# A change to a kernel

A Trainium2 kernel in Tile. Each change is traced through the code before it is run; then its result is given, and at the end why.

## The inputs

From the reference program:

~~~python
D_MODEL = 1024
BATCH = 1
SEQ = 512
DEPTH = 2
N_MIXERS = 2
NORM_EPS = 1e-6
D_RNN = 128 * round(4 * D_MODEL / (3 * 128))
LRU_BLOCKS = 16
LRU_BLOCK = D_RNN // LRU_BLOCKS
LRU_C = 8.0
CONV_WIDTH = 4
FOX_HEADS = 16
FOX_HEAD_DIM = D_MODEL // FOX_HEADS
QUERY_BLOCK = 128
PEER_HEADS = 8
PEER_KEYS = 128
PEER_EXPERTS = PEER_KEYS * PEER_KEYS
PEER_TOPK = 16
PEER_QDIM = 256
PEER_HALF = PEER_QDIM // 2
TOKEN_CHUNK = 128
kernel_name = 'hybrid_rglru_fox_peer_adaln'
~~~

The reference program's inputs, by name, type and shape:

~~~text
x: float32 [1, 512, 1024]
c: float32 [1, 1024]
l0_mix_norm_g: float32 [1024]
l0_mix_mod_w: float32 [1024, 3072]
l0_mix_mod_b: float32 [3072]
l0_lru_in_w: float32 [1024, 2816]
l0_lru_conv_w: float32 [4, 1408]
l0_lru_conv_b: float32 [1408]
l0_lru_ra_w: float32 [16, 88, 88]
l0_lru_ra_b: float32 [1408]
l0_lru_ri_w: float32 [16, 88, 88]
l0_lru_ri_b: float32 [1408]
l0_lru_lambda: float32 [1408]
l0_lru_out_w: float32 [1408, 1024]
l0_ffn_norm_g: float32 [1024]
l0_ffn_mod_w: float32 [1024, 3072]
l0_ffn_mod_b: float32 [3072]
l0_peer_q_w: float32 [1024, 2048]
l0_peer_subkey1: float32 [8, 128, 128]
l0_peer_subkey2: float32 [8, 128, 128]
l0_peer_u: float32 [16384, 1024]
l0_peer_v: float32 [16384, 1024]
l1_mix_norm_g: float32 [1024]
l1_mix_mod_w: float32 [1024, 3072]
l1_mix_mod_b: float32 [3072]
l1_fox_in_w: float32 [1024, 4112]
l1_fox_f_b: float32 [16]
l1_fox_q_norm_g: float32 [64]
l1_fox_k_norm_g: float32 [64]
l1_fox_out_w: float32 [1024, 1024]
l1_ffn_norm_g: float32 [1024]
l1_ffn_mod_w: float32 [1024, 3072]
l1_ffn_mod_b: float32 [3072]
l1_peer_q_w: float32 [1024, 2048]
l1_peer_subkey1: float32 [8, 128, 128]
l1_peer_subkey2: float32 [8, 128, 128]
l1_peer_u: float32 [16384, 1024]
l1_peer_v: float32 [16384, 1024]
~~~

## The kernel

This version passes the check below. Parts that the changes do not touch are left out, as marked.

~~~python
import itertools
import concourse.bass as bass
import concourse.tile as tile
from concourse import mybir
F32 = mybir.dt.float32
F32R = mybir.dt.float32r
BF = mybir.dt.bfloat16
F16 = mybir.dt.float16
I32 = mybir.dt.int32
U32 = mybir.dt.uint32
AF = mybir.ActivationFunctionType
OP = mybir.AluOpType
AX = mybir.AxisListType
PSUM = bass.MemoryType.PSUM
S = 512
D = 1024
TC = S // 128
KD = D // 128
DR = 1408
NR = DR // 128
EPS = 1e-6
# ... lines 22 to 28 stand in the diff
ROWN = [TOPK // (i + 1) for i in range(TOPK)]
ROWO = [sum(ROWN[:i]) for i in range(TOPK)]
NCAND = sum(ROWN)
NEG = -3.0e38
NFIRST = 68
XT = 32
EARLY = (4, 0, 0, 2, 0, 2, 2, 2)
NEARLY = sum(EARLY)
PUMP = (4.15, 1.35)
QROWS = 6
LAG = 2
AHEAD = 6
RX = 20
RS = 1.6
GP = ((54.4 + 1.3 * RX) * RS + 119.7 + 1.35 * (XT - RX)) / (NFIRST - 13)
GSCALE = 32768.0
M1 = 6
RING = 8
MB = 2
LP = 1.55
AT = 4
LAGR = 5
LAGP = 2
# ... lines 52 to 57 stand in the diff
    return tc.tile_pool(reuse_waits="tile", **kw)
def padded(pool, n, shape, dtype, **kw):
    size = 1
    for x in shape[1:]:
        size *= x
    t = pool.tile([shape[0], n + size], dtype, **kw)[:, n:]
    return t if len(shape) == 2 else t.rearrange("p (a b c) -> p a b c", b=shape[2], c=shape[3])
def bcast_rows(ap, n, length):
    return bass.AP(tensor=ap.tensor, offset=ap.offset, ap=[[0, n], [1, length]])
def setup(tc, ctx, g, x, c, out):
    nc = tc.nc
    g.tc, g.nc = tc, nc
    g.const = ctx.enter_context(pool(tc, name="const", bufs=1))
    g.hp = ctx.enter_context(pool(tc, name="hp", bufs=1))
    g.wraw = ctx.enter_context(pool(tc, name="wraw", bufs=2))
    g.wsp = ctx.enter_context(pool(tc, name="wsp", bufs=4))
    g.rows = ctx.enter_context(pool(tc, name="rows", bufs=1))
    g.small = ctx.enter_context(pool(tc, name="small", bufs=2))
    g.work = ctx.enter_context(pool(tc, name="work", bufs=2))
    g.dram = ctx.enter_context(pool(tc, name="dram", bufs=1, space=bass.MemoryType.DRAM))
    g.sc = g.const.tile([128, D], F32, name="sc")
    nc.sync.dma_start(g.sc, bcast_rows(c, 128, D))
    nc.scalar.activation(g.sc, g.sc, AF.Silu)
    xs = [g.dram.tile([S, D], F32, name=f"xs{i}") for i in range(3)]
    g.outs = [x[0], *xs, out[0]]
    g.xdram = x[0]
    ji = offsets(g, g.work)
    g.ident = g.const.tile([128, 128], F32, name="ident")
    nc.vector.tensor_scalar(g.ident, ji, 0.0, None, op0=OP.is_equal)
    g.identr = g.const.tile([128, 128], F32R, name="identr")
    nc.vector.tensor_copy(g.identr, g.ident)
    g.mhalf = g.const.tile([128, 1], F32, name="mhalf")
    nc.vector.memset(g.mhalf, -0.5)
    g.spare = g.const.tile([128, 48], F32, name="spare")
    g.order = range(TC)
    g.nw = None
def offsets(g, pool):
    ji = pool.tile([128, 128], I32, name="ji", tag="ji", bufs=1)
    g.nc.gpsimd.iota(ji, pattern=[[1, 128]], base=0, channel_multiplier=-1)
    return ji
def load_x(g, queue):
# ... lines 99 to 103 left out
def x_loads(g, queue):
# ... lines 105 to 108 left out
    for t in range(TC):
# ... lines 110 to 112 left out
        yield
def store_x(g, t, half=None):
    ds = slice(0, D) if half is None else slice(half * 512, half * 512 + 512)
# ... lines 116 to 122 left out
class Stream:
    def __init__(self, g, items, ahead=3):
        self.g, self.ahead = g, ahead
        self.blocks = [(i, b) for i in items for b in range(i[2])]
        self.raw, self.parts = None, []
# ... lines 128 to 135 left out
    def fetch(self):
        (src, shape, n), b = next(x for x in self.blocks[len(self.parts):] if x[1] == 0)
        self.loads += 1
        raw, bufs = self.g.wraw, 2
# ... lines 140 to 143 left out
    def fill(self, last):
        g, nc = self.g, self.g.nc
        last = min(last, len(self.blocks) - 1)
        while len(self.parts) <= last:
            (src, shape, n), b = self.blocks[len(self.parts)]
# ... lines 149 to 155 left out
            if src is self.folded:
                self.pin(nc.scalar.activation(hi, raw, AF.Copy))
                c = slice(32, 32 + FH)
                self.pin(nc.vector.tensor_sub(hi[:, :, c], raw[:, :, c], hi[:, :, :FH]))
                self.parts.append((hi,))
                continue
# ... lines 162 to 167 left out
            self.parts.append((hi, lo))
    def more(self, n):
        self.pin = self.g.tc.keep_in_program_order
        self.fill(len(self.parts) + n - 1)
        self.pin = lambda x: x
    def take(self, ahead=None):
        self.fill(self.n + (self.ahead if ahead is None else ahead))
        self.n += 1
        got, self.parts[self.n - 1] = self.parts[self.n - 1], None
        return got
def mod_gen(g, pool, mwT, sub, rows, bufs=2, pin=True, queue=None, ring=None, unit=1.2):
    nc = g.nc
    rows = list(rows)
    def load(r):
        wf = pool.tile([128, D], F32, name="mw", tag="gat", bufs=ring or bufs)
        (queue or nc.sync).dma_start(wf, mwT[r])
        return wf
    got = [load(r) for r in rows[:bufs]]
    yield 0.01
    for k, r in enumerate(rows):
        wf = got.pop(0)
        dot = g.small.tile([128, 1], F32, name="mdot", tag="mdot")
        i = nc.vector.scalar_tensor_tensor(wf, wf, 1.0, g.sc, op0=OP.mult, op1=OP.mult, accum_out=dot)
        if pin:
            g.tc.keep_in_program_order(i)
        if KD <= r < 2 * KD:
            nc.vector.tensor_scalar(dot, dot, sub.b[:, r:r + 1], 1.0, op0=OP.add, op1=OP.add)
# ... lines 195 to 199 left out
        yield unit
def mod_pool(g, pool, mwT, sub, rows, bufs):
    nc = g.nc
    V, A, P = nc.vector, nc.scalar, nc.gpsimd
    pin = g.tc.keep_in_program_order
    if any(KD <= r < 2 * KD for r in rows):
        bg = pool.tile([128, KD], F32, name="mbg", tag="mbg", bufs=1)
        V.scalar_tensor_tensor(bg, sub.b[:, KD:2 * KD], 1.0, sub.g, op0=OP.add, op1=OP.mult)
    def summed(r, wf):
        dot = pool.tile([128, 1], F32, name="qdot", tag="qdot", bufs=4)
        pin(A.activation(wf, wf, AF.Copy, accum_out=dot))
        if KD <= r < 2 * KD:
            A.activation(sub.cols[r], dot, AF.Identity, scale=sub.g[:, r - KD:r - KD + 1], bias=bg[:, r - KD:r - KD + 1])
        else:
            A.activation(sub.cols[r], dot, AF.Identity, bias=sub.b[:, r:r + 1])
    def load(r):
        wf = pool.tile([128, D], F32, name="mq", tag="mq", bufs=bufs)
        nc.sync.dma_start(wf, mwT[r])
        return wf
    got = [load(r) for r in rows[:bufs - LAG]]
    late = []
    yield
    for k, r in enumerate(rows):
        wf = got.pop(0)
        pin(P.tensor_tensor(wf, wf, g.sc, op=OP.mult))
        late.append((r, wf))
# ... lines 226 to 229 left out
        yield
    for x in late:
        summed(*x)
def later(credit):
    yield credit
# ... lines 235 to 238 left out
    ps = psum.tile([128, S], F32, name="pacc", tag="acc")
# ... lines 240 to 245 left out
    ps = psum.tile([128, 4, 128], F32, name="nat", tag=tag, bufs=bufs)
# ... lines 247 to 251 left out
def split(g, hi, lo, raw, eng=None):
    g.nc.scalar.activation(hi, raw, AF.Copy)
    (eng or g.nc.vector).tensor_sub(lo, raw, hi)
def norm_first(g, mwT, sub):
    tc, nc = g.tc, g.nc
    V, A, T = nc.vector, nc.scalar, nc.tensor
# ... lines 258 to 262 left out
    with pool(tc, name="mw0", bufs=10) as mw, pool(tc, name="nw", bufs=2) as nw, \
# ... lines 264 to 268 left out
        def loads():
# ... lines 270 to 277 left out
            for k in range(1, KD):
                fetch(KD + k)
                fetch(k)
                if k in (1, 3):
                    yield
                    g.stream.fetch()
            yield
# ... lines 285 to 287 left out
        V.scalar_tensor_tensor(bg, sub.b[:, KD:2 * KD], 1.0, sub.g, op0=OP.add, op1=OP.mult)
# ... lines 289 to 294 left out
        def dot(r):
            wf = rows.pop(r).rearrange("p a b -> p (a b)")
            d = nw.tile([128, 1], F32, name="dot", tag="dot", bufs=4)
            pin(V.scalar_tensor_tensor(wf, wf, 1.0, g.sc, op0=OP.mult, op1=OP.mult, accum_out=d))
            def column():
                if r < KD:
                    pin(A.activation(cols[r], d, AF.Identity, bias=sub.b[:, r:r + 1]))
                else:
                    k = r - KD
                    pin(A.activation(cols[r], d, AF.Identity, scale=sub.g[:, k:k + 1], bias=bg[:, k:k + 1]))
# ... lines 305 to 315 left out
        w, ps, hold = [], [], []
# ... lines 317 to 328 left out
        def finish(k):
            hk = nw.tile([128, S], F32, name="hk", tag="hk")
            pin(A.activation(hk, xt[k], AF.Identity, scale=cols[KD + k], bias=cols[k]))
# ... lines 332 to 355 left out
def normed_rows(g, nw, t, bufs=3):
    nc = g.nc
    V, A = nc.vector, nc.scalar
# ... lines 359 to 361 left out
    half = [slice(i * D // 2, (i + 1) * D // 2) for i in range(2)]
    for i in range(2):
        A.activation(xn[:, half[i]], X[:, half[i]], AF.Square, scale=D ** -0.5, accum_out=ss[:, i:i + 1])
    ms = nw.tile([128, 1], F32, name="ms", tag="ms")
    V.tensor_scalar(ms, ss[:, 0:1], ss[:, 1:2], EPS, op0=OP.add, op1=OP.add)
# ... lines 367 to 371 left out
def squares(g, t, i):
# ... lines 373 to 376 left out
    half = slice(i * D // 2, (i + 1) * D // 2)
    g.tc.keep_in_program_order(g.nc.scalar.activation(xn[:, half], g.X[t][:, half], AF.Square, scale=D ** -0.5,
                                                      accum_out=ss[:, i:i + 1]))
def root(g, t):
    _, ss, ms, rs = g.rown[t]
    pin = g.tc.keep_in_program_order
    pin(g.nc.vector.tensor_scalar(ms, ss[:, 0:1], ss[:, 1:2], EPS, op0=OP.add, op1=OP.add))
    pin(g.nc.gpsimd.tensor_tensor(rs, ms, g.mhalf, op=OP.pow))
def scaled(g, t):
    xn, rs = g.rown[t][0], g.rown[t][3]
    for i in range(2):
        half = slice(i * D // 2, (i + 1) * D // 2)
        g.tc.keep_in_program_order(g.nc.vector.tensor_scalar(xn[:, half], g.X[t][:, half], rs, None, op0=OP.mult))
def norm(g, cols, ffn):
    tc, nc = g.tc, g.nc
    V, A, T = nc.vector, nc.scalar, nc.tensor
# ... lines 393 to 395 left out
    with pool(tc, name="hw", bufs=2) as nw, pool(tc, name="nps1", bufs=1, space=PSUM) as psum:
        if ffn:
            tc.keep_in_program_order(A.activation(g.spare[:, 0:1], g.mhalf, AF.Gelu))
        def finish(k, src, cs, act):
            n = cs.stop - cs.start
            hk = nw.tile([128, n], F32, name="hk", tag=f"hk{n}")
            A.activation(hk.rearrange("p (t c) -> p t c", c=128), src, AF.Identity, scale=cols[KD + k], bias=cols[k])
# ... lines 403 to 407 left out
        def blocks(xn, parts):
            for k in range(KD):
                T.transpose(parts[k // 4][:, k % 4, :], xn[:, k * 128:(k + 1) * 128], g.ident)
        cs = slice(first * 128, first * 128 + (TC - 1) * 128)
# ... lines 412 to 434 left out
        yield h
        with pool(tc, name="npsb", bufs=1, space=PSUM) as psumb:
            b = [psumb.tile([128, 4, 128], F32, name=f"xb{i}") for i in range(2)]
            blocks(xn, b)
            yield
            for k in range(KD):
                finish(k, b[k // 4][:, k % 4, :].unsqueeze(1), slice(last * 128, last * 128 + 128), False)
            yield psumb.tile([128, S], F32, name="xc")
# ... lines 443 to 447 left out
    ps = [psum.tile([128, S], F32, name="pacc", tag="acc")[:, :n] for _ in range(m)]
# ... lines 449 to 461 left out
    ps = (psum.tile([128, S], F32, name="pacc", tag="acc") if bank is None else bank)[:, :n]
# ... lines 463 to 475 left out
def out_plan(src, nk):
    plan = []
    for half in range(2):
        k = 0
        while k < nk:
            n = 2 if k + 4 <= nk else 1
            m = min(2, nk - k)
            plan.append((src[half][:, k:k + n * m, :], (m, 512), n))
            k += n * m
    return plan
def out_proj(g, psum, y, nk, grow, bg, third):
    T = g.nc.tensor
    yhi, ylo = y
    load_x(g, g.nc.gpsimd)
    for half in range(2):
# ... lines 491 to 494 left out
        def products(t, w, k0, n):
            ts = slice(t * 128, (t + 1) * 128)
# ... lines 497 to 509 left out
        for t in range(TC):
# ... lines 511 to 514 left out
            add_gated(g, t, slice(half * 512, half * 512 + 512), acc[t], grow)()
# ... lines 516 to 531 left out
    def tile(self, *a, **k):
        self.n += 1
        return self.pools[(self.n - 1) % len(self.pools)].tile(*a, **k)
# ... lines 535 to 551 left out
def lru_plan(in_w, gates, out_w):
    plan = []
    for j in range(NR + 1):
        if j < NR:
            plan += [(in_w[j], (KD, 128), 2)]
        if j == NR or j and j % 2 == 0:
            plan += [(gates[o], (2, 3, 128), 1) for o in range(j - 2 + j % 2, j)]
    return plan + out_plan(out_w, NR)
def lru(g, h, head, conv, bias, lam, during, grow_fn, after):
    tc, nc = g.tc, g.nc
    V, A = nc.vector, nc.scalar
    with pool(tc, name="lruy", bufs=1) as ly:
# ... lines 564 to 566 left out
        with pool(tc, name="lru", bufs=1) as lp, pool(tc, name="lruw", bufs=2) as lw:
# ... lines 568 to 580 left out
            A.activation(th, az, AF.Tanh, scale=0.5)
            V.tensor_scalar(den, th, 3.0, None, op0=OP.add)
            V.reciprocal(den, den)
            V.tensor_scalar(u, th, -1.0, 1.0, op0=OP.mult, op1=OP.add)
# ... lines 585 to 594 left out
            with pool(tc, name="lps2", bufs=2, space=PSUM) as psum2:
# ... lines 596 to 599 left out
                def gates(chunks):
                    sg, T, m = {}, {}, {}
                    for o in chunks:
                        gh, gl = g.stream.take()
                        ins = [i for i in (o - 1, o, o + 1) if 0 <= i < NR]
                        for w in range(2):
# ... lines 606 to 611 left out
                            sg[o, w] = lw.tile([128, S], F32, name=f"sg{w}", tag=f"sg{w}")
                            A.activation(sg[o, w], ps, AF.Tanh, scale=0.5, bias=gb[:, w, o:o + 1])
                    for o in chunks:
                        r = sg[o, 0]
                        T[o] = lw.tile([128, S], F32, name="T", tag="T")
                        A.activation(T[o], r, AF.Tanh, scale=sp2[:, o:o + 1], bias=sp2[:, o:o + 1])
                        A.activation(r, r, AF.Exp, scale=sp4[:, o:o + 1], bias=sp4[:, o:o + 1])
                    for o in chunks:
                        m[o] = lw.tile([128, S], F32, name="m", tag="m")
                        tc.keep_in_program_order(A.activation(m[o], T[o], AF.Sqrt, scale=0.25))
                    for o in chunks:
                        a, i_ = sg[o, 0], sg[o, 1]
                        V.scalar_tensor_tensor(m[o], a, 1.0, m[o], op0=OP.add, op1=OP.mult)
                        V.scalar_tensor_tensor(i_, i_, 1.0, xc[o], op0=OP.add, op1=OP.mult)
                        V.tensor_mul(m[o], m[o], i_)
                        hs = T[o]
                        V.tensor_tensor_scan(hs, a, m[o], 0.0, op0=OP.mult, op1=OP.add)
                        V.tensor_mul(hs, hs, ge[o])
                        split(g, yhi[:, o, :], ylo[:, o, :], hs)
                for j in range(NR):
# ... lines 632 to 636 left out
                    A.activation(xc[j], ps, AF.Identity, scale=cv[:, j, 3:4], bias=cv[:, j, 4:5])
                    for k in (2, 1, 0):
                        V.scalar_tensor_tensor(xc[j], xp[:, k:k + S], cv[:, j, k:k + 1], xc[j],
                                               op0=OP.mult, op1=OP.add)
                    xh[j] = lw.tile([128, S], F32R, name="xh", tag="xh", bufs=4)
                    xl[j] = lw.tile([128, S], F32R, name="xl", tag="xl", bufs=4)
                    split(g, xh[j], xl[j], xc[j])
# ... lines 644 to 657 left out
def finish_mixer(g, y, nk, grow, after):
    with pool(g.tc, name="ysp", bufs=1) as yp, pool(g.tc, name="mw", bufs=2) as mw, \
# ... lines 660 to 663 left out
        for k in range(nk):
            split(g, yhi[:, k, :], ylo[:, k, :], y[:, k, :])
        out_proj(g, psum, (yhi, ylo), nk, grow, Background(*after(mw)), mw)
def atanh2(g, out, u, u2):
    V = g.nc.vector
    V.tensor_mul(u2, u, u)
    n = 8
    V.tensor_scalar(out, u2, 2.0 / (2 * n + 1), 2.0 / (2 * n - 1), op0=OP.mult, op1=OP.add)
    for k in range(n - 2, -1, -1):
        V.tensor_mul(out, out, u2)
        V.tensor_scalar(out, out, 2.0 / (2 * k + 1), None, op0=OP.add)
# ... lines 675 to 687 left out
def peer_plan(q_w, sk, uT, v):
    plan = []
    up = [(uT[c], (KD, 128), 2) for c in range(PK // 2)]
    for hd in range(PH):
        q = (q_w[hd], (KD, 128), 2)
        ups = [up[c // 2] for c in ups_after(hd)[::2]]
        plan += [q, (sk[hd], (2, 128), 1), *ups] if hd else [*ups, q, (sk[hd], (2, 128), 1)]
    down = [(v[c], (2, 512), 2) for c in range(PK // 2)]
    plan += [up[c // 2] for c in FIRST[NEARLY::2]]
    for k in range(-AHEAD // 2, PK // 2):
        if k >= 0:
            plan.append(down[k])
        if k + AHEAD // 2 < PK // 2 and not stored(k + AHEAD // 2):
            plan.append(up[k + AHEAD // 2])
    return plan
def peer(g, norm_fn, u, v, grow_fn, query_rows, nq, last_rows, nd, cost):
    tc, nc = g.tc, g.nc
    V, A, T = nc.vector, nc.scalar, nc.tensor
    ND = nd * 128
    NB = ND // 16
    NX = ND - XT
# ... lines 709 to 711 left out
    with pool(tc, name="pk", bufs=1) as pk:
# ... lines 713 to 724 left out
        def first_up(psum, c, ps=None):
# ... lines 726 to 729 left out
        done = proj_early(g, eps, h, 2, NX, lambda: next(steps))
        bank = next(steps)
        for i, c in enumerate(ups_after(0)):
            if i == 2:
                done.append(proj_t(g, None, h, NX, bank))
            first_up(eps, c, done[i] if i < 3 else None)
# ... lines 736 to 762 left out
        def search(hd):
# ... lines 764 to 767 left out
            for i in range(8):
                n = ROWN[i]
                V.tensor_tensor(cand[:, :, ROWO[i]:ROWO[i] + n], v2[:, :, 0:n],
                                v1[:, :, i:i + 1].to_broadcast([128, TC, n]), op=OP.add)
            V.tensor_tensor(cand[:, :, ROWO[8]:NCAND], v1[:, :, 8:16],
                            v2[:, :, 0:1].to_broadcast([128, TC, 8]), op=OP.add)
# ... lines 774 to 833 left out
        def fold(x, n, last):
            while n > 2:
                V.tensor_tensor(x[:, 0:n // 2, :], x[:, 0:n:2, :], x[:, 1:n:2, :], op=OP.add)
                n //= 2
            a, b = (x[:, i, :].rearrange("p (h k) -> p h k", h=PH) for i in range(2))
            V.tensor_tensor(last, a, b, op=OP.add)
        def route_half(t, q):
# ... lines 841 to 872 left out
            yield RS * (2.75, 3.4)[q]
# ... lines 874 to 879 left out
            yield RS * (2.5, 3.85)[q]
        def weights():
# ... lines 882 to 885 left out
            V.tensor_reduce(gs, ex, axis=AX.X, op=OP.add)
            V.reciprocal(gs, gs)
        def route(t):
            for q in range(2):
                yield from route_half(t, q)
# ... lines 891 to 896 left out
            if t >= nd - 1:
                ei = (pk if t >= nd else rt).tile([128, 128], I32, name="ei", tag="ei" if t >= nd else "back")
                V.scalar_tensor_tensor(ei, e[0], float(PK), e[1], op0=OP.mult, op1=OP.add)
                e.append(ei)
            yield RS * 1.1
        def looked_up(t, pu, pw, psum):
            pin = tc.keep_in_program_order
            gt, ei = routes[t][2:]
            own = slice(128 - XT, 128)
            def groups(to, of):
                for s in range(SG):
                    nc.gpsimd.dma_start(to[s * XT:(s + 1) * XT], of[own, s * XT:(s + 1) * XT])
# ... lines 909 to 912 left out
            def fetch(j):
                if j < RX:
# ... lines 915 to 918 left out
                    else:
                        if n == 0:
                            env["pair"] = pw.tile([128, 2, D], F32, name="two", tag=tag, bufs=3 if tag == "st" else 2)
                        r = env["pair"][:, n]
# ... lines 923 to 931 left out
            for s in range(SG - 1):
                nc.gpsimd.dma_start(hn[s * XT:(s + 1) * XT], hn[own])
            yield 0.1
            yield 0.1
            for j in range(XT):
                while len(rows) <= j:
# ... lines 938 to 940 left out
                    yield 0.1
# ... lines 942 to 946 left out
                yield 1.35 if "xr" in env else RS * 1.3
            A.activation(act, act, AF.Gelu)
            back = rt.tile([128, 128], F32, name="back", tag="back")
            for s in range(SG):
                nc.gpsimd.dma_start(back[own, s * XT:(s + 1) * XT], act[s * XT:(s + 1) * XT])
            yield 0.1
            V.tensor_mul(back[own], back[own], gt[own])
            most = rt.tile([128, 1], F32, name="mostc")
            V.memset(most, 1.0)
            V.tensor_reduce(most[own], back[own], axis=AX.X, op=OP.max, apply_absolute_value=True)
            V.tensor_scalar(most[own], most[own], 1.0e-30, None, op0=OP.max)
            inv = rt.tile([128, 1], F32, name="inv")
            V.reciprocal(inv[own], most[own])
            V.tensor_scalar(gt[own], back[own], inv[own], None, op0=OP.mult)
            V.tensor_copy(back, most.to_broadcast([128, 128]))
            env["back"] = back
        def most_of(psum):
# ... lines 964 to 966 left out
            yield 0.1
        def between_steps(main, side, credit):
            due = 0.0
            for x in main:
                yield x
                due += x
                while side and due > 0:
# ... lines 974 to 976 left out
                    else:
                        yield c
                        due -= credit[int("xr" in env)]
            if side:
                yield from side
        def dense_gates(t, pu, pw, psum, todo):
# ... lines 983 to 1002 left out
            yield 1.5
            def products(n, p2, pg):
                st = pw.tile([128, 128, 16], F32, name="st", tag="st", bufs=3)
                for q in range(4):
# ... lines 1007 to 1015 left out
                    A.activation(st[:, :, q * 4:q * 4 + 4], gps.rearrange("p t e -> p e t"), AF.Copy, scale=1.0 / GSCALE)
# ... lines 1017 to 1021 left out
            for b in range(8):
                bs = slice(b * 16, b * 16 + 16)
# ... lines 1024 to 1030 left out
                yield 2.4
                if todo:
                    products(*todo.pop())
                    yield 0.1
# ... lines 1035 to 1038 left out
                yield 2.3
# ... lines 1040 to 1042 left out
        def gathered(t, out):
# ... lines 1044 to 1054 left out
            for j in range(0, RING, 2):
                tc.keep_in_program_order(nc.gpsimd.tensor_copy(act[:, 127:128], env["gated"][:, 0, 0:1]))
                ahead += [fetch(u, j), fetch(u, j + 1)]
                yield 0.0
            for j in range(128):
# ... lines 1060 to 1064 left out
                yield 1.2
            A.activation(act, act, AF.Gelu)
            V.tensor_mul(act, act, gt)
            for j in range(128):
# ... lines 1069 to 1074 left out
                else:
                    i = V.scalar_tensor_tensor(acc, r, w, acc, op0=OP.mult, op1=OP.add)
                tc.keep_in_program_order(i)
                yield 1.2
            out.append(acc)
            if last_rows:
                yield from last_rows(env["gat"])
# ... lines 1082 to 1095 left out
        with pool(tc, name="ups", bufs=1, space=PSUM) as psum:
# ... lines 1097 to 1101 left out
            with pool(tc, name="pu", bufs=1) as pu, pool(tc, name="pw", bufs=2) as pw:
                todo = []
                order = (nd - 1, *range(nd - 1), *range(nd, TC))
                parts = [*[route(t) for t in order], *[dense_gates(t, pu, pw, psum, todo) for t in range(nd)]]
                bg = Background(parts[0], between_steps(itertools.chain(*parts[1:-1]), looked_up(nd - 1, pu, pw, psum), (RS * 1.85, 4.6)),
                                parts[-1], most_of(psum))
# ... lines 1108 to 1119 left out
        with pool(tc, name="vw", bufs=2) as vw, pool(tc, name="vps", bufs=2, space=PSUM) as psum:
# ... lines 1121 to 1144 left out
            def gated(c):
# ... lines 1146 to 1155 left out
                env["gated"] = wh
                return lambda: pin(V.tensor_sub(wl, at, wh))
            def expert_out(i, t, halves=(0, 1)):
                wh, wl, vh, vl = ready[i]
                ts = slice(t * 128, (t + 1) * 128)
# ... lines 1161 to 1171 left out
            gated(0)()
            low = gated(2)
            for i in range(0, PK - 4, 2):
# ... lines 1175 to 1178 left out
                for j in (i, i + 1):
# ... lines 1180 to 1183 left out
                    if j > i:
                        low = gated(j + 3) if j + 3 < PK else None
# ... lines 1186 to 1197 left out
            for t in range(TC - 1, -1, -1):
# ... lines 1199 to 1202 left out
                    scaled(g, 1)
                late = []
                for d in range(2):
                    ds = slice(d * 512, d * 512 + 512)
                    if t == 0 and not g.outs:
                        for i in last:
                            expert_out(i, t, (d,))
                    add = add_gated(g, t, ds, acc[t][d] if t < nd else rest[t - nd][0][:, ds], env["grow"])
                    if t:
                        add()
                        if g.outs:
                            squares(g, t, d)
                    else:
                        late.append(add)
                for d, add in enumerate(late):
                    add()
                    if not g.outs:
                        store_x(g, t, d)
                if not g.outs:
                    if t:
                        store_x(g, t)
                elif t:
                    if t < TC - 1:
                        scaled(g, t + 1)
                    root(g, t)
                    if t == 1:
                        g.stream.more(1)
            g.order = range(TC - 1, -1, -1)
def log_sigmoid(g, lp, z, n):
    V, A = g.nc.vector, g.nc.scalar
    a, b, c, d = (lp.tile([n, S], F32, name=f"ls{i}", tag=f"ls{i}") for i in range(4))
    A.activation(a, z, AF.Abs)
    A.activation(a, a, AF.Tanh, scale=0.5)
    V.tensor_scalar(b, a, 3.0, None, op0=OP.add)
    V.reciprocal(b, b)
    V.tensor_scalar(a, a, -1.0, 1.0, op0=OP.mult, op1=OP.add)
    V.tensor_mul(a, a, b)
    atanh2(g, c, a, b)
    V.tensor_scalar(d, z, 0.0, None, op0=OP.min)
    V.tensor_sub(d, d, c)
    return d
# ... lines 1244 to 1251 stand in the diff
    V, A, T = nc.vector, nc.scalar, nc.tensor
    cx = g.dram.tile([FH, 2, 4, S], F32R, name="cx")
    with pool(tc, name="foxy", bufs=1) as fy:
        y = fy.tile([128, KD, S], F32, name="y")
        eguard = pool(tc, name="eps", bufs=2, space=PSUM)
        eps = eguard.__enter__()
        order = list(g.order)
        with pool(tc, name="fox", bufs=1) as fp:
            steps = norm_fn()
            hhi, hlo = h = next(steps)
            vt = fp.tile([128, TC, D], F32, name="vt")
            def values(half, own, psum, ws, between=None):
                acc = {t: psum.tile([128, 512], F32, name="vacc", tag="vacc", bufs=2) for t in own}
                for i in range(KD // 2):
                    if len(ws) == i:
                        ws.append(g.stream.take(0))
                    whi, wlo = ws[i]
                    if between and i == 2:
                        between()
                    for k in (2 * i, 2 * i + 1):
                        for t in own:
                            ts = slice(t * 128, (t + 1) * 128)
                            T.matmul(acc[t], hhi[:, k, ts], whi[:, k % 2, :], start=(k == 0), stop=False)
                            T.matmul(acc[t], hhi[:, k, ts], wlo[:, k % 2, :], start=False, stop=False)
                            T.matmul(acc[t], hlo[:, k, ts], whi[:, k % 2, :], start=False, stop=(k == KD - 1))
                for t in own:
                    A.activation(vt[:, t, half * 512:half * 512 + 512], acc[t], AF.Copy, scale=0.5)
            ws = []
            values(0, order[:2], eps, ws, lambda: next(steps))
            for _ in steps:
                pass
            qgc = fp.tile([128, 1], F32, name="qgc")
            nc.sync.dma_start(qgc, qg)
            kgc = fp.tile([128, 1], F32, name="kgc")
            nc.sync.dma_start(kgc, kg)
            V.tensor_scalar(qgc, qgc, FE ** -0.5, None, op0=OP.mult)
            fbc = fp.tile([FH, 1], F32, name="fbc")
            nc.sync.dma_start(fbc, fb)
            sel = fp.tile([128, 128 + NU * 4 - 2], F32, name="sel")
            V.memset(sel, 0.0)
            for hd in range(2):
# ... lines 1293 to 1301 left out
            with pool(tc, name="foxf", bufs=1) as ff, \
# ... lines 1303 to 1305 left out
                wf, = g.stream.take()
                for k in range(KD):
                    for x in h:
                        T.matmul(ps, wf[:, k, :], x[:, k, :], start=(k == 0 and x is hhi), stop=(k == KD - 1 and x is hlo))
                z = ff.tile([FH, S], F32, name="z")
                A.activation(z, ps[32:32 + FH], AF.Copy)
                V.scalar_tensor_tensor(z, ps[:FH], fbc, z, op0=OP.add, op1=OP.add)
                lf = log_sigmoid(g, ff, z, FH)
                one = ff.tile([FH, S], F32, name="one")
                V.tensor_tensor(one, z, z, op=OP.is_equal)
                cum = ff.tile([FH, S], F32, name="cum")
                V.tensor_tensor_scan(cum, one, lf, 0.0, op0=OP.mult, op1=OP.add)
                oner = ff.tile([FH, S], F32R, name="oner")
                V.tensor_copy(oner, one)
                ch = ff.tile([FH, S], F32R, name="ch")
                cl = ff.tile([FH, S], F32R, name="cl")
                split(g, ch, cl, cum)
                nch = ff.tile([FH, S], F32R, name="nch")
                ncl = ff.tile([FH, S], F32R, name="ncl")
                V.tensor_scalar(nch, ch, -1.0, None, op0=OP.mult)
                V.tensor_scalar(ncl, cl, -1.0, None, op0=OP.mult)
                for side, rows in enumerate(((oner, oner, ch, cl), (nch, ncl, oner, oner))):
                    for i, r in enumerate(rows):
                        tc.keep_in_program_order(nc.gpsimd.dma_start(cx[:, side, i, :], r))
                for i in range(2):
                    for u in range(NU):
                        ps = psum.tile([128, 128], F32, name="selps", tag="selps", bufs=2)
                        T.transpose(ps, chosen(i, u), g.ident)
                        A.activation(selT[:, i, u, :], ps, AF.Copy)
                ws = []
                values(1, order[:2], eps, ws)
                values(1, order[2:], psum, ws)
            eguard.__exit__(None, None, None)
            with pool(tc, name="foxw", bufs=2) as fw, \
                    pool(tc, name="fps", bufs=2, space=PSUM) as psum:
                pin = tc.keep_in_program_order
                n = S // NU
                stacks, pending = {}, []
                count = {"chunk": 0, "slot": 0}
                def product(*a, **k):
                    pin(T.matmul(*a, **k))
                def soon(chunks, act, slot=0):
                    pending.append((count["chunk"] + chunks, slot, act))
                def proj(done):
                    whi, wlo = g.stream.take()
                    ps = psum.tile([128, S], F32, name="pacc", tag="acc")
                    for k in range(KD):
                        product(ps, whi[:, k, :], hhi[:, k, :], start=(k == 0), stop=False)
                        product(ps, whi[:, k, :], hlo[:, k, :], start=False, stop=False)
                        product(ps, wlo[:, k, :], hhi[:, k, :], start=False, stop=(k == KD - 1))
# ... lines 1356 to 1371 stand in the diff
                    def evicted(i, gc):
                        def done(ps):
                            sqs.append(fw.tile([128, S], F32, name="sq", tag="sq", bufs=2))
                            A.activation(sqs[i], ps, AF.Square)
                            raw.append(fw.tile([128, S], F32, name="raw", tag=f"raw{i}"))
                            A.activation(raw[i], ps, AF.Copy, scale=gc)
                            if i:
                                soon(SQL, squares)
                        return done
                    def squares():
                        ss = psum.tile([128, n], F32, name="ssq", tag="n", bufs=1)
                        for i, sq in enumerate(sqs):
                            for u in range(NU):
                                product(ss, chosen(i, u), sq[:, u * n:(u + 1) * n], start=(i == 0 and u == 0),
                                        stop=(i == 1 and u == NU - 1))
                        V.tensor_scalar(ss, ss, 1.0 / FE, EPS, op0=OP.mult, op1=OP.add)
                        V.reciprocal(ss, ss)
                        A.activation(ss, ss, AF.Sqrt)
                        root.extend(fw.tile([128, n], F32R, name=x, tag=x, bufs=1) for x in ("rh", "rl"))
                        split(g, *root, ss)
                        soon(lag, lambda: scaled_by(0))
                        soon(lag + 2, lambda: scaled_by(1))
                        soon(lag + 2, lambda: stacked(j, raw), (j - 1) * 8)
                    def scaled_by(i):
                        b = psum.tile([128, S], F32, name="rsb", tag="n", bufs=1)
                        for u in range(NU):
                            us = slice(u * n, (u + 1) * n)
                            product(b[:, us], selT[:, i, u, :], root[0], start=True, stop=False)
                            product(b[:, us], selT[:, i, u, :], root[1], start=False, stop=True)
                        V.tensor_mul(raw[i], raw[i], b)
                    for i, gc in enumerate((qgc, kgc)):
                        yield from proj(evicted(i, gc))
                def stacked(j, raw):
                    qn, kn = raw
                    stacks[j] = []
                    for par in range(2):
                        own = slice(par * 64, par * 64 + 64)
                        oth = slice(64 - par * 64, 128 - par * 64)
                        hd = j * 2 + par
                        qs = fw.tile([128, S], F32R, name="qs", tag="qs", bufs=4)
                        qx = fw.tile([68, S], F32R, name="qx", tag="qx", bufs=4)
                        A.activation(qs[own], qn[own], AF.Copy)
                        V.tensor_sub(qs[oth], qn[own], qs[own])
                        A.activation(qx[0:64], qn[own], AF.Copy)
                        nc.gpsimd.dma_start(qx[64:68], cx[hd, 0])
                        stacks[j].append([qs, qx])
                    for par in range(2):
                        own = slice(par * 64, par * 64 + 64)
                        oth = slice(64 - par * 64, 128 - par * 64)
                        hd = j * 2 + par
                        ks = fw.tile([128, S], F32R, name="ks", tag="ks", bufs=4)
                        kx = fw.tile([68, S], F32R, name="kx", tag="kx", bufs=4)
                        A.activation(ks[own], kn[own], AF.Copy)
                        A.activation(ks[oth], kn[own], AF.Copy)
                        V.tensor_sub(kx[0:64], kn[own], ks[own])
# ... lines 1427 to 1440 stand in the diff
                def due(every=False):
                    k = 0
                    while k < len(pending):
                        c, slot, act = pending[k]
                        if count["slot"] >= slot and (every or count["chunk"] >= c):
                            pending.pop(k)
                            act()
                        else:
                            k += 1
                def step(m=1):
                    for _ in range(m):
                        if live[0]:
                            live[0] = next(fill, 0) is None
                        count["chunk"] += 1
                        due()
                class Head:
                    pass
                def scores(x, qb):
                    if qb == 0:
                        x.pt = []
                    m = (qb + 1) * 128
                    qsl = slice(qb * 128, m)
                    qs, qx, ks, kx = stacks[x.j][x.par]
                    sc = psum.tile([128, S], F32, name="s", tag="s")
                    product(sc[:, :m], qs[:, qsl], ks[:, :m], start=True, stop=False)
                    product(sc[:, :m], qx[:, qsl], kx[:, :m], start=False, stop=True)
                    nm = fw.tile([128, 1], F32, name="nm", tag="nm", bufs=4)
                    V.tensor_tensor_reduce(out=sc[:, :m], in0=sc[:, :m], in1=mask[:, S - m:], scale=-1.0, scalar=-NEG,
                                           op0=OP.add, op1=OP.min, accum_out=nm)
                    p = fw.tile([128, S], F32, name="p", tag="p", bufs=3)
                    l = fw.tile([128, 1], F32, name="l", tag="l", bufs=4)
                    A.activation(p[:, :m], sc[:, :m], AF.Exp, bias=nm, scale=-1.0, accum_out=l)
                    V.reciprocal(l, l)
                    V.tensor_scalar(p[:, :m], p[:, :m], l, None, op0=OP.mult)
                    return p
                def turned(x, qb, p):
                    tp = psum.tile([128, TC, 128], F32, name="tp", tag="tp")
                    for kb in range(qb + 1):
                        pin(T.transpose(tp[:, kb, :], p[:, kb * 128:kb * 128 + 128], g.ident))
                    half = qb // 2
                    if qb == 2 * half:
                        x.pt.append([fw.tile([128, qb + 2, 256], F32R, name=f"{t}{half}", tag=f"{t}{half}", bufs=1)
                                     for t in ("pth", "ptl")])
                    pth, ptl = x.pt[half]
                    hsl = slice(qb % 2 * 128, qb % 2 * 128 + 128)
                    split(g, pth[:, :qb + 1, hsl], ptl[:, :qb + 1, hsl], tp[:, :qb + 1, :])
                def summed(x, half):
                    if half == 0:
                        x.o = psum.tile([128, S], F32, name="o", tag="o", bufs=1)
                    nk = 2 * half + 2
                    for kb in range(nk):
                        first = max(0, kb - 2 * half) * 128
                        v = x.vs[:, kb, 2 * x.par:2 * x.par + 2, :].rearrange("p a b -> p (a b)")
                        for w in x.pt[half]:
                            product(x.o[:, half * 256 + first:half * 256 + 256], v, w[:, kb, first:],
                                    start=(kb == 0 and w is x.pt[half][0]), stop=(kb == nk - 1 and w is x.pt[half][1]))
                    if half == 0:
                        return
# ... lines 1499 to 1511 stand in the diff
                while True:
                    i = count["slot"]
                    hd, qb = divmod(i, TC)
                    now = None
                    if i < slots:
                        x = Head()
                        x.j, x.par = divmod(hd, 2)
                        if qb == 0:
                            heads.append(x)
                        x = heads[-1]
                        now = (x, qb, scores(x, qb))
                    elif not pending and not live[0]:
                        break
                    at = (i - LAGP - LAGS) % TC, (i - LAGP - LAGS) // TC
                    if at[0] == 0 and 0 <= at[1] < 2 * KD:
                        x = heads[at[1]]
                        if x.par:
                            x.vs, x.vj = heads[at[1] - 1].vs, heads[at[1] - 1].vj
                        else:
                            x.vs = fw.tile([128, TC, 4, 64], F32R, name="vs", tag="vs", bufs=1)
                            x.vj = vt[:, :, x.j * 128:(x.j + 1) * 128]
                            split(g, x.vs[:, :, 0:4:3, :], x.vs[:, :, 1:3, :], x.vj.rearrange("p t (a b) -> p t a b", b=64))
                    pace += PACE
                    m = int(pace)
                    pace -= m
                    step(m - m // 2)
                    before.append(now)
                    was = before.pop(0) if len(before) > LAGP else None
                    if was:
                        turned(*was)
                    step(m // 2)
                    if at[0] in (1, 3) and 0 <= at[1] < 2 * KD:
                        summed(heads[at[1]], at[0] // 2)
                    count["slot"] += 1
                    due()
                    if i % 6 == 2:
                        bg.pump(1.2)
                    if i == slots - 8:
                        grow = grow_fn(psum)
                bg.finish()
        finish_mixer(g, y, KD, grow, after)
def model(tc, *aps):
    from contextlib import ExitStack
# ... lines 1555 to 1557 left out
    with ExitStack() as ctx:
        setup(tc, ctx, g, a["x"], a["c"], a["out"])
        mods = {p: Ctx() for p in subs}
        for p, m in mods.items():
            m.g = g.const.tile([128, KD], F32, name="gain_" + p)
            m.b = g.const.tile([128, 3 * KD], F32, name="bias_" + p)
            m.gate = g.const.tile([128, KD], F32, name="gate_" + p)
            m.cols = [g.const.tile([128, 1], F32, name=f"col_{p}{r}") for r in range(2 * KD)]
            m.cols += [m.gate[:, r:r + 1] for r in range(KD)]
# ... lines 1567 to 1572 left out
        gate = range(16, 24)
        every = (*first, *gate)
        def mod(p, pool, rows=(*first, *gate), bufs=2, queue=tc.nc.gpsimd, ring=None):
# ... lines 1576 to 1578 left out
        def grow(p):
            return lambda psum: row_of(g, psum, mods[p].gate, "grow")
# ... lines 1581 to 1584 left out
        g.stream = Stream(g, lru_plan(*arg("lru_", "in", "gates", "out"))
                          + peer_plan(*arg("l0_", "qw", "sk", "uT", "vp"))
                          + fox_plan(*arg("fox_", "qk", "v", "f", "og", "out"))
                          + peer_plan(*arg("l1_", "qw", "sk", "uT", "vp")))
# ... lines 1589 to 1593 left out
        lru(g, h, head, *arg("lru_", "conv", "bias", "lam"),
            lambda p: (mod("l0_mix", p, gate, MB), mod("l0_ffn", p, first, MB), mod("l1_mix", p, every[:AT], MB)),
            grow("l0_mix"), lambda p: ())
        peer(g, normed("l0_ffn"), flat("l0_u"), flat("l0_v"), grow("l0_ffn"),
             lambda p: (queried("l0_ffn", p, gate), queried("l1_mix", p, every[AT:])), 30 / 15, None, 3, PUMP)
        fox(g, normed("l1_mix"), *arg("fox_", "fb", "qg", "kg"), lambda p: (mod("l1_ffn", p, first[M1:], 1),),
            grow("l1_mix"), lambda p: (later(2.4), mod("l1_ffn", p, first[:M1], 4)))
        peer(g, normed("l1_ffn"), flat("l1_u"), flat("l1_v"), grow("l1_ffn"),
             lambda p: (queried("l1_ffn", p, gate),), 9 / 15, None, 3, PUMP)
        drop_x(g)
def layouts(inp):
# ... lines 1605 to 1628 left out
    for w, name in enumerate(("l0_lru_ra_w", "l0_lru_ri_w")):
        blk = f[name]
        n, b = blk.shape[0], blk.shape[1]
        full = np.zeros((DR, DR), np.float32)
        for i in range(n):
            full[i * b:(i + 1) * b, i * b:(i + 1) * b] = blk[i]
# ... lines 1635 to 1645 left out
    wf = np.zeros((D, 128), np.float32)
    wf[:, :FH] = wf[:, 32:32 + FH] = w[:, 3 * D:3 * D + FH]
    o["fox_f"] = blocks(wf)[0]
# ... lines 1649 to 1663 left out
NAMES = ["x", "c",
# ... lines 1665 to 1667 left out
         *(l + n for l in ("l0_", "l1_") for n in ("qw", "sk", "uT", "u", "v", "vp")),
         "out"]
def kernel(**inputs):
    import concourse.bacc as bacc
    from concourse.bass_utils import run_bass_kernel_spmd
# ... lines 1673 to 1681 left out
~~~

## The check

Each version is built for the chip and then run in the instruction-level simulator with its race detector on. The run must end, and the outputs must be finite and agree with the reference within bounds. A version can fail by a data race, a semaphore race, a deadlock, NaN or inf, wrong values, a read of memory that it has not written, or a refusal by the build. The simulator fills memory that was never written with NaN and refuses most reads of bytes that still belong to an earlier tile. Tile gives a tile its slot at its first write; tiles of one tag take their slots in the order in which the code first writes them, while other ready work may be reordered; a deadlock over slots is found when the kernel is built. The race detector takes semaphore waits and drains, with what follows from them, as order. Queue order serves between TensorE's matmuls and transposes, except in the row-tile case below; on another engine it does not order a compute instruction's write after an earlier compute instruction's read, whatever the distance. It also counts as data races, when nothing orders them, two engines on one PSUM bank and 32-partition quadrant, reads included; two matmuls from different row tiles of one tiling mode into one bank and quadrant; and two Pool instructions in which different Q7 cores both read or both write the same 16 partitions, the cores being counted from each operand's start partition. A wait on an engine's compute instruction covers its earlier compute instructions. Most reads of SBUF or PSUM bytes last written under another tensor's name are refused, padding included.

## Change 1, to the kernel above

~~~diff
--- before.py
+++ after.py
@@ -22,7 +22,6 @@
 FH = 16
 FE = 64
 NU = 2
-LATE = 2
 PH = 8
 PK = 128
 TOPK = 16
@@ -52,6 +51,7 @@
 LAGS = 1
 SQL = 4
 PACE = 2.15
+FOXED = [(int(x[0] == "G"), int(x[1])) for x in "P0 G0 G1 P1 P2 P3 P4 G2 P5 P6 P7 G3 G4 G5 G6 G7".split()]
 class Ctx:
     pass
 def pool(tc, **kw):
@@ -1244,8 +1244,8 @@
 def fox_plan(wqk, wv, wf, wog, out_w):
     blk = (KD, 128)
     vp = out_plan(wv, KD)
-    plan = vp[:KD // 4] + [(wf, blk, 1)] + vp[KD // 4:] + [(wqk[0], blk, 2)] + [(wog[j], blk, 1) for j in range(LATE)]
-    plan += [(wqk[j], blk, 2) for j in range(1, KD)] + [(wog[j], blk, 1) for j in range(LATE, KD)]
+    plan = vp[:KD // 4] + [(wf, blk, 1)] + vp[KD // 4:]
+    plan += [(wog[j], blk, 1) if gate else (wqk[j], blk, 2) for gate, j in FOXED]
     return plan + out_plan(out_w, KD)
 def fox(g, norm_fn, fb, qg, kg, during, grow_fn, after):
     tc, nc = g.tc, g.nc
@@ -1356,16 +1356,17 @@
                         if k == KD - 1:
                             done(ps)
                         yield
-                def early_gate(j):
+                gated, mixed = set(), set()
+                def gate_of(j):
                     def done(ps):
-                        A.activation(y[:, j, :], ps, AF.Tanh, scale=0.5)
-                    return proj(done)
-                def late_gate(j):
-                    def done(ps):
-                        sg = fw.tile([128, S], F32, name="sg", tag="sq", bufs=2)
-                        A.activation(sg, ps, AF.Tanh, scale=0.5)
-                        soon(0, lambda: V.scalar_tensor_tensor(y[:, j, :], sg, 1.0, y[:, j, :], op0=OP.add, op1=OP.mult),
-                             (j + 1) * 8 + LAGP + LAGS)
+                        gated.add(j)
+                        for par in range(2):
+                            own = slice(par * 64, par * 64 + 64)
+                            if (j, par) not in mixed:
+                                A.activation(y[own, j, :], ps[own], AF.Tanh, scale=0.5)
+                                continue
+                            A.activation(ps[own], ps[own], AF.Tanh, scale=0.5)
+                            V.scalar_tensor_tensor(y[own, j, :], ps[own], 1.0, y[own, j, :], op0=OP.add, op1=OP.mult)
                     return proj(done)
                 def pair(j, lag):
                     raw, root, sqs = [], [], []
@@ -1427,14 +1428,8 @@
                         nc.gpsimd.dma_start(kx[64:68], cx[hd, 1])
                         stacks[j][par] += [ks, kx]
                 def fillers():
-                    yield from pair(0, 12)
-                    for j in range(LATE):
-                        yield from early_gate(j)
-                    yield from pair(1, LAGR)
-                    for j in range(2, KD):
-                        yield from pair(j, LAGR)
-                    for j in range(LATE, KD):
-                        yield from late_gate(j)
+                    for gate, j in FOXED:
+                        yield from gate_of(j) if gate else pair(j, LAGR if j else 12)
                 bg = Background(*during(fw))
                 fill = fillers()
                 live = [True]
@@ -1499,13 +1494,16 @@
                     own = slice(x.par * 64, x.par * 64 + 64)
                     oth = slice(64 - x.par * 64, 128 - x.par * 64)
                     yj = y[own, x.j, :].rearrange("p (a b) -> p a b", b=128)
-                    to = x.vj[own] if x.j < LATE else yj
+                    to = x.vj[own]
                     parts = [x.o[w].rearrange("p (a b) -> p a b", b=128) for w in (own, oth)]
                     A.activation(to, parts[1], AF.Copy)
+                    mixed.add((x.j, x.par))
+                    if x.j not in gated:
+                        V.tensor_tensor(yj, parts[0], to, op=OP.add)
+                        return
                     V.tensor_tensor(to, parts[0], to, op=OP.add)
-                    if x.j < LATE:
-                        V.scalar_tensor_tensor(yj, yj, 1.0, to, op0=OP.add, op1=OP.mult)
-                step(4 * KD + LATE * KD)
+                    V.scalar_tensor_tensor(yj, yj, 1.0, to, op0=OP.add, op1=OP.mult)
+                step(6 * KD)
                 heads, before = [], []
                 pace = 0.0
                 slots = 8 * KD
~~~

### Trace

1. The hunks in order.
 - `LATE = 2` is deleted.
 - `FOXED` is added: 16 (gate, j) pairs parsed from a string.
 - `fox_plan`: the weight stream after the value blocks now follows `FOXED`.
 - `early_gate` and `late_gate` become `gate_of`, with Python sets `gated` and `mixed`. It touches `y`, the PSUM tag "acc" in place, and drops the `sg` tile of tag "sq" and its `soon` entry.
 - `fillers` walks `FOXED`.
 - `summed`: `to` is always `x.vj[own]` (a view of `vt`), with two endings.
 - The first step count becomes `6 * KD`.

2. Names. `LATE` has no remaining use in any printed line of the new version; `step(6 * KD)` replaces the last one. Lines that are left out are said to be untouched, so none is assumed to use it. `FOXED` parses "P0" to (0, 0) and "G7" to (1, 7). The string holds P0..P7 and G0..G7 once each, so every pair and gate is produced once.

3. Does the stream order match the takes? The plan puts `(wqk[j], blk, 2)` for P and `(wog[j], blk, 1)` for G. `pair` runs `proj` twice, each doing one `g.stream.take()`, and `gate_of` runs it once. Both sides iterate `FOXED`, so block n meets take n. `yield from gate_of(j) if gate else pair(j, LAGR if j else 12)` parses as one conditional operand, and pair 0 keeps lag 12.

4. Are the first chunks unchanged? P0 16 + G0 8 + G1 8 + P1 16 = 48 chunks, and `6 * KD` = 48. The old count was 32 + 16 = 48 in the same order.

5. Are the stacks ready for `scores`? Later projections end at chunks P2 64, P3 80, P4 96, G2 104, P5 120, P6 136, P7 152, G3 160, G4 168, G5 176, G6 184, G7 192. `done` runs one before the count moves, so for end c, `squares` comes at c+3 and `stacked` at c+10 with lag 5. The chunk count at the start of slot i is 48 + int(2.15 i).
 - P1: 58 against slot 8 at 65.
 - P2: 74 against slot 16 at 82.
 - P4: 106 against slot 32 at 116.
 - P5: 130 against slot 40 at 134.
 - P6: 146 against slot 48 at 151.
 - P7: 162 against slot 56 at 168.
 
 P5 is the tightest, with four chunks in hand. No `stacks[x.j]` lookup is missing.

6. Can the ring of `raw` (two buffers per tag) lock? It is enough that the first eviction of pair j+2 is traced after `stacked(j)`. P5's is at chunk 112, and `stacked(3)` comes at 90 with slot bound 16 (slot 19). P6: 128 against `stacked(4)` at 106. P7: 144 against `stacked(5)` at 130, slot about 38 against the bound 32. All are in order. `sq`, two buffers: `squares` at c+3 reads both before any next eviction at c+8. `rh`/`rl`, one buffer: last read at c+10, and the next `squares` is at c+19 or later. The removed `sg` only relieves tag "sq".

7. Does the main loop stop too soon? The old late gates left `soon` entries, the last with slot bound 67. Now those are gone, and `elif not pending and not live[0]: break` decides. Head 15's second `summed` needs (i - 3) % 4 = 3 and (i - 3) // 4 = 15, so i = 66. After slot 65 the chunk count is 48 + int(141.9) = 189; after slot 66 it is 48 + int(144.05) = 192. Chunk 192 still yields None, so `live[0]` stays true; the 193rd `next` returns 0 in slot 67. At i = 66 and i = 67 no break can happen, and at 68 it does. Head 15 is finished, with a slot to spare.

8. Gate against mixing, at both extremes. G2 ends at chunk 104, in slot 26. Head 4 is mixed at slot 22, so `(2, 0)` takes the multiply branch. Head 5's `summed` is also due at slot 26, after both `step` calls in that trip. The count after slot 25 is 48 + 55 = 103, and slot 26 makes 106, so G2 comes first: `(2, 1)` is not mixed and `y[64:128, 2]` receives tanh. `gated` holds 2, so head 5 then computes `(yj + 1) * to`. G7 meets the same case: chunk 192 falls in the second `step` of slot 66, head 14 was mixed at 62, and head 15 follows gated. G3 (about slot 52) finds heads 6 and 7 mixed at 30 and 34. Every (j, par) thus gets exactly one product of sum and (tanh + 1).

9. Values. `vt` carries scale 0.5, so (tanh + 1) times the sum is the sigmoid gate, in either order, as in the removed code.

10. Is `vt` still wanted when `summed` overwrites it? `x.vs` is split from all of `x.vj` at the even head's `at[0] == 0`, at slot 8j + 3. The odd head reuses that `vs`. The first write into `vj` is at slot 8j + 6, and each pair owns its own 128 columns. `values` ended before the loop. Tile tracks the write after the split's read, so neither data nor order is lost.

11. Operands. `A.activation(ps[own], ps[own], AF.Tanh, scale=0.5)` writes fp32 to PSUM from ScalarE, which the Trainium skill's PSUM page allows. `V.scalar_tensor_tensor(y[own, j, :], ps[own], 1.0, y[own, j, :], ...)` has one PSUM input, and that page allows at most one. In `summed`, `V.tensor_tensor(yj, parts[0], to)` also has one. The gated product has two SBUF inputs, both starting at partition `par * 64`, so the VectorE page's hang condition on different start quadrants is absent.

12. PSUM order and slots. In the bank of `ps`, ACT writes a half, VectorE reads it, and ACT may go on to the other half: quadrants 0-1 and 2-3 differ, and Tile serializes one bank's engines anyway. The next user of that "acc" slot waits for the VectorE read, which depends on the in-place Tanh of `ps[own]` and on `y` written by an earlier traced `summed`. Its TensorE products stand earlier in the pinned order too, so no cycle forms. The next group begins with `start=(k == 0)`, so stale bits do not matter.

13. Unwritten bytes. `y[own, j]` is read by the gate only if `(j, par)` is in `mixed`, whose branch wrote it through `V.tensor_tensor(yj, ...)`; `summed` reads it only if gated, after tanh was written. `vt` is written whole. No new tile is added, so space does not grow.

14. Weighing. Nothing found fails. The riskiest places are the loop end, closed by `live[0] = next(fill, 0) is None` keeping the loop alive through slot 67, and the gate's read of `y`, closed by `if (j, par) not in mixed`. The forecast is a pass, with residual doubt over lines left out.

Verdict before the run: it passes the check (chance of passing: 89 in 100).

### Result

The version passed the check.

## Why change 1 passed

A near version read memory that it had not written, or went out of bounds:

~~~text
RuntimeError: Attempt to read data for sbuf tensor y_14800 (id: 2177) accessed memory that's potentially conflicting with
  - hn_2319 (line 63, 
~~~

From that version to this one:

~~~diff
--- before.py
+++ after.py
@@ -1357,7 +1357,15 @@
                             done(ps)
                         yield
-                def early_gate(j):
+                gated, mixed = set(), set()
+                def gate_of(j):
                     def done(ps):
-                        A.activation(y[:, j, :], ps, AF.Tanh, scale=0.5)
+                        gated.add(j)
+                        for par in range(2):
+                            own = slice(par * 64, par * 64 + 64)
+                            if (j, par) not in mixed:
+                                A.activation(y[own, j, :], ps[own], AF.Tanh, scale=0.5)
+                                continue
+                            A.activation(ps[own], ps[own], AF.Tanh, scale=0.5)
+                            V.scalar_tensor_tensor(y[own, j, :], ps[own], 1.0, y[own, j, :], op0=OP.add, op1=OP.mult)
                     return proj(done)
                 def pair(j, lag):
@@ -1422,5 +1430,5 @@
                 def fillers():
                     for gate, j in FOXED:
-                        yield from early_gate(j) if gate else pair(j, LAGR if j else 12)
+                        yield from gate_of(j) if gate else pair(j, LAGR if j else 12)
                 bg = Background(*during(fw))
                 fill = fillers()
@@ -1490,4 +1498,8 @@
                     parts = [x.o[w].rearrange("p (a b) -> p a b", b=128) for w in (own, oth)]
                     A.activation(to, parts[1], AF.Copy)
+                    mixed.add((x.j, x.par))
+                    if x.j not in gated:
+                        V.tensor_tensor(yj, parts[0], to, op=OP.add)
+                        return
                     V.tensor_tensor(to, parts[0], to, op=OP.add)
                     V.scalar_tensor_tensor(yj, yj, 1.0, to, op0=OP.add, op1=OP.mult)
~~~

The easiest break is the order of gating and mixing, which `FOXED` makes vary by head. By count, head 4 is mixed at slot 22 but G2 reaches chunk 104 only in slot 26, before head 5's `summed`. So one `y[:, 2, :]` needs both orders.

Two tests keep this right. In `summed`, `if x.j not in gated:` makes the first touch a pure write, `V.tensor_tensor(yj, parts[0], to, op=OP.add)`. In `gate_of`, `if (j, par) not in mixed` stores a bare tanh for an unmixed half; a mixed half is multiplied by (tanh + 1) from `ps[own]`. Each half gets one product.

The near version lacks both tests. Its `summed` always runs `V.scalar_tensor_tensor(yj, yj, 1.0, to, ...)`, and its `early_gate` is the only other writer of `y` there. For a head mixed before its gate, `yj` has no writer yet, so the read meets bytes still under another name: the message has `y_14800` against `hn_2319`. Head 4's half is the likely first reader, as the message names no instruction.

The rule is the check's: most reads of bytes last written under another tensor's name are refused, and this one was. Past that refusal (not run), `early_gate` would overwrite the mixed result with tanh alone.

On a chip. No chip run of this version is shown, and a pass in the simulator leaves that open.

The trace in hindsight. Steps 8 and 13 decided it: 8 finds both orders by slot, and 13 shows every read of `y[own, j]` follows a write under that name, the very read the near version fails on.

Step 6 is false for pair 0: "last read at c+10". With lag 12 it is c+17 (16, then 19, then 33); `squares` of P1 comes at 51, so the ring still holds. Step 5 is one chunk high at slot 40: the binary value of 2.15 lies just below 2.15, so the running `pace` has released 85 chunks by then, not 86. The count is 133, not 134, and P5 has three chunks in hand, which is still enough. The other slot and chunk numbers recount correctly.

The pass settles, for the simulator, the early loop exit of step 7 and the in-place PSUM tanh of steps 11 and 12. The doubt over left-out lines did not matter here.

To carry over. When a reordering lets a two-factor product meet its factors in either order, count which arrives first for each index, and check that the first arrival only writes the shared buffer and the second combines with it.
